# A change to a kernel

A Trainium2 kernel in raw Bass. Each change is traced through the code before it is run; then its result is given, and at the end why.

## The inputs

From the reference program:

~~~python
D_MODEL = 2048
BATCH = 1
SEQ = 256
DEPTH = 1
DEC_BATCH = 8
DEC_SEQ = 8
PAST_LEN = 2048
PAGE_SIZE = 128
NORM_EPS = 1e-6
RWKV_HEAD_DIM = 64
RWKV_WIDTH = D_MODEL // 2
RWKV_HEADS = RWKV_WIDTH // RWKV_HEAD_DIM
W_LORA = 96
A_LORA = 96
G_LORA = 256
RWKV_PROJ = 3 * RWKV_WIDTH + W_LORA + A_LORA + G_LORA
RWKV_GN_EPS = 64e-5
V_DIM = 128
MLA_WIDTH = D_MODEL - RWKV_WIDTH
MLA_HEADS = MLA_WIDTH // V_DIM
Q_LORA = 512
KV_LORA = 256
NOPE_DIM = 128
ROPE_DIM = 64
ROPE_THETA = 10000.0
MLA_SCALE = (NOPE_DIM + ROPE_DIM) ** -0.5
Q_BLOCK = 128
IN_PROJ = RWKV_PROJ + Q_LORA + KV_LORA + ROPE_DIM
MIX_WIDTH = RWKV_WIDTH + MLA_WIDTH
MEM_TOKENS = 256
MEM_HEADS = 4
MEM_HEAD_DIM = 128
MEM_WIDTH = MEM_HEADS * MEM_HEAD_DIM
MEM_SCALE = MEM_HEAD_DIM ** -0.5
N_GROUPS = 4
EXPERTS_PER_GROUP = 8
N_EXPERTS = N_GROUPS * EXPERTS_PER_GROUP
TOP_K = 2
EXPERT_FF = 512
MOE_BLOCK = 128
kernel_name = "hymba_rwkv7_mla_hmoe_step"
F32 = jnp.float32
~~~

The reference program's inputs, by name, type and shape:

~~~text
x_prompt: float32 [1, 256, 2048]
x_sample: float32 [8, 8, 2048]
mem_prompt: float32 [1, 256, 2048]
cache_kv_latent: float32 [1, 160, 128, 256]
cache_k_rope: float32 [1, 160, 128, 64]
cache_mem_k: float32 [1, 8, 256, 4, 128]
cache_mem_v: float32 [1, 8, 256, 4, 128]
state_rwkv: float32 [1, 8, 16, 64, 64]
state_rwkv_shift: float32 [1, 8, 3520]
page_table: int32 [8, 16]
ln_mix_g: float32 [1, 2048]
w_in: float32 [1, 2048, 4352]
rwkv_mu: float32 [1, 3520]
rwkv_w0: float32 [1, 1024]
rwkv_w_w2: float32 [1, 96, 1024]
rwkv_a0: float32 [1, 1024]
rwkv_w_a2: float32 [1, 96, 1024]
rwkv_w_g2: float32 [1, 256, 1024]
rwkv_k_k: float32 [1, 1024]
rwkv_k_a: float32 [1, 1024]
rwkv_r_k: float32 [1, 16, 64]
rwkv_gn_g: float32 [1, 1024]
rwkv_gn_b: float32 [1, 1024]
mla_q_norm_g: float32 [1, 512]
mla_w_qb: float32 [1, 512, 1536]
mla_kv_norm_g: float32 [1, 256]
mla_w_kvb: float32 [1, 256, 2048]
w_out: float32 [1, 2048, 2048]
ln_mem_g: float32 [1, 2048]
mem_norm_g: float32 [1, 2048]
w_mq: float32 [1, 2048, 512]
w_mk: float32 [1, 2048, 512]
w_mv: float32 [1, 2048, 512]
w_mo: float32 [1, 512, 2048]
ln_moe_g: float32 [1, 2048]
w_router_c: float32 [1, 2048, 4]
b_router_c: float32 [1, 4]
w_router_f: float32 [1, 2048, 32]
b_router_f: float32 [1, 32]
w_gate: float32 [1, 32, 2048, 512]
w_up: float32 [1, 32, 2048, 512]
w_down: float32 [1, 32, 512, 2048]
final_norm_g: float32 [2048]
~~~

## The kernel

This version passes the check below. Parts that the changes do not touch are left out, as marked.

~~~python
import math
from contextlib import ExitStack
import concourse.bass as bass
import numpy as np
from concourse import mybir
F32 = mybir.dt.float32
I32 = mybir.dt.int32
ALU = mybir.AluOpType
ACT = mybir.ActivationFunctionType
AX = mybir.AxisListType
D = 2048
DT = D // 128
SEQ, NB, ND = 256, 8, 8
TILE = (128, 128, NB * ND)
T = sum(TILE)
# ... lines 16 to 27 left out
NE = NG * EG
FF = 512
SL = 64
# ... lines 31 to 56 left out
        at, n = TABLE_AT[name]
# ... lines 58 to 94 left out
class Shared:
    def __init__(self):
        self.finished = []
    def semaphore(self, nc, name):
        self.finished.append(nc.alloc_semaphore(name))
        return self.finished[-1]
# ... lines 101 to 108 left out
        at, n = VECTOR_AT[name]
        return self.vectors[:, at:at + n]
    def table(self, name):
        at, n = TABLE_AT[name]
# ... lines 113 to 122 left out
def front_and_project(nc, d, S, outs):
    total = len(IN_TILES)
    MIXED = [s for s, (t, _, _) in enumerate(IN_TILES) if t < 28]
    with ExitStack() as ctx:
        sem = lambda n: S.semaphore(nc, "in_" + n)
        sb = lambda n, s, t=F32: ctx.enter_context(nc.sbuf_tensor(n, s, t))
        ps = lambda n: ctx.enter_context(nc.psum_tensor(n, [128, 512], F32))
        wh0 = sb("w_in_high0", [128, DT, 128], FR); x_ss = sb("x_ss", [128, 3]); x_root = sb("x_root", [128, 3]); x_inv = sb("x_inv", [128, 3])
        one_mu = sb("one_mu", [128, 28]); ends = sb("mix_ends", [128, 2, 9, 14]); one_ka = sb("one_ka", [128, HP]); neg_kk = sb("neg_kk", [128, HP])
        with nc.sbuf_tensor("x_tokens", [128, 3, D], F32) as x, nc.sbuf_tensor("vector_rows", [128, 2, 128], F32) as rows, nc.sbuf_tensor("prev_rows", [8, RPROJ], F32) as prev_rows:
# ... lines 133 to 137 left out
        last = S.st_out[0:126, 0:256]
# ... lines 139 to 144 left out
        sq, nrm, root = part(0, T), part(1, T), part(2, T)
# ... lines 146 to 160 left out
        squares = [S.xh[:, :, :].rearrange("p t n -> p (t n)")[:, D * e:D * e + D] for e in (0, 1, 0)]
# ... lines 162 to 526 left out
CHAIN = [(1, 0), (2, 3), (4, 5), (6, 7)] + [(0, 0)] * 5
# ... lines 528 to 532 left out
    both = lambda m, q, e: [((m, q, h), e) for h in range(2)]
# ... lines 534 to 544 left out
        first, second = CHAIN[c]
# ... lines 546 to 569 left out
def rwkv_heads(nc, d, S, outs, sb):
    with ExitStack() as ctx:
        sem = lambda n: S.semaphore(nc, n)
        ident = S.ident
        X_W, SOLVE_W, TMP_W = 5120, HP * 576, 3840
        names = [("cum", FULL), ("epos", HP * 336), ("bb", FULL), ("tmp", TMP_W), ("einv", FULL), ("X", X_W), ("solve", SOLVE_W), ("st_in", 2048), ("extra", 512)]
        at = {n: sum(w for _, w in names[:i]) for i, (n, _) in enumerate(names)}
        S.arena = sb("rw_arena", [128, sum(w for _, w in names)])
        S.at_X, S.at_solve = at["X"], at["solve"]
# ... lines 579 to 595 left out
        rows = {n: x[:, 0:2048].rearrange("p (m n) -> p m n", n=128) for n, x in tok.items()}
# ... lines 597 to 605 left out
        S.nn = flat("X", 0, 4096).rearrange("p (c j n) -> p c j n", c=NCH, j=HP)
        assert at["epos"] == at["cum"] + FULL and HP * 336 >= 2560 and at["tmp"] == at["bb"] + FULL and FULL + 1536 == 4096
        S.y = y = S.al
# ... lines 609 to 614 left out
        bank = [ctx.enter_context(nc.psum_tensor(f"hb{i}", [128, 512], F32)) for i in range(8)]
# ... lines 616 to 618 left out
        B = lambda n: bank[AT[n] % 8]
# ... lines 620 to 641 left out
        with nc.Block() as block:
# ... lines 643 to 708 left out
            def _(pe):
# ... lines 710 to 953 left out
                for c in range(HP + 1):
                    first, second = CHAIN[c]
# ... lines 956 to 982 left out
            def _(act):
# ... lines 984 to 1048 left out
                def squares(p):
# ... lines 1050 to 1079 left out
            def _(dve):
# ... lines 1081 to 1093 left out
                def evict(n):
# ... lines 1095 to 1100 left out
                    src, halves = B(n)[:, :], lambda x: S.table(x).rearrange("p (z t) -> p z t", z=2).unsqueeze(1).to_broadcast([128, 8, 2, CH])
# ... lines 1102 to 1188 left out
                def invert(p):
                    empty_of(dve, "A", ("gs", p))
                    dve.reciprocal(inv_g[p], inv_g[p]).then_inc(g_inverted, 1)
# ... lines 1192 to 1207 left out
                for c in range(HP + 1):
                    first, second = CHAIN[c]
# ... lines 1210 to 1232 left out
def mla_project(nc, d, S, outs):
    with ExitStack() as ctx:
        sb = lambda n, s, t=F32: ctx.enter_context(nc.sbuf_tensor(n, s, t))
        ps = lambda n, s=(128, 512): ctx.enter_context(nc.psum_tensor(n, list(s), F32))
        sem = lambda n: S.semaphore(nc, n)
# ... lines 1238 to 1242 left out
        squares = S.q_lat[:, 0, 0:6, :]
        bank = [ps(f"p_proj{i}") for i in range(4)]; p_rot = [ps("p_rot0"), ps("p_rot1")]; p_tok = [ps("p_tok0"), ps("p_tok1")]
        qb_in = [sem("qb_in_first"), sem("qb_in_rest")]; kvb_in = sem("kvb_in")
        produced = sem("q_produced"); copied = [sem("q_copied_v"), sem("q_copied_a")]; gained = sem("q_gained"); squared = sem("feature_squared"); sums_made = sem("feature_sums_made"); summed = sem("feature_summed"); rooted = sem("feature_rooted")
        inverted = sem("feature_inverted"); turned_by = sem("rope_scaled"); key_steps = sem("key_steps"); latents = sem("latents_made")
# ... lines 1248 to 1258 left out
        at = {output: k for k, output in enumerate(outputs)}
# ... lines 1260 to 1441 left out
def mla_prompt(nc, d, S):
    with ExitStack() as ctx:
        sb = lambda n, s, t=F32: ctx.enter_context(nc.sbuf_tensor(n, s, t))
        ps = lambda n, s=(128, 1024): ctx.enter_context(nc.psum_tensor(n, list(s), F32))
        sem = lambda n: S.semaphore(nc, n)
# ... lines 1447 to 1453 left out
        with nc.Block() as block:
            @block.sync
            def _(sp):
                sp.wait_ge(q_apart, 2)
                for a in range(4):
                    rows = slice(32 * a, 32 * a + 32)
# ... lines 1460 to 1462 left out
                for a in range(4):
                    rows = slice(32 * a, 32 * a + 32)
# ... lines 1465 to 1468 left out
            def _(pool):
# ... lines 1470 to 1472 left out
                last_row = pool.to_reg(NPHYS * 8 - 1)
# ... lines 1474 to 1554 left out
            def _(act):
                def exponentials(g):
# ... lines 1557 to 1560 left out
                    for x in range(4):
                        act.activation(prob[:, g % 2, x, 0:w], score[:, g % 2, x, 0:w], ACT.Exp, bias=stat[:, 1, g, x:x + 1], scale=MLA_SCALE,
                                       accum_out=stat[:, 2, g, x:x + 1]).then_inc(exped, 1)
# ... lines 1564 to 1572 left out
NBUF = 3
NCB = (KVL + ROPE) // 32
def page_buffers(nc, S, sb):
    S.lat = [sb(f"lat{i}", [128, NPG, KVL]) for i in range(NBUF)]; S.rope = [sb(f"rope{i}", [128, NPG, ROPE]) for i in range(NBUF)]
    S.key_turned = S.semaphore(nc, "k_turned")
    S.lat_in = [S.semaphore(nc, f"lat_in{i}") for i in range(NBUF)]; S.rope_in = [S.semaphore(nc, f"rope_in{i}") for i in range(NBUF)]
def first_keys(S, c):
    home, at = (S.lat[NBUF - 1], 512 * c) if c < 8 else (S.rope[NBUF - 1], 512 * (c - 8))
# ... lines 1581 to 1584 left out
def gather_pages(pool, d, S, b, last_row):
    for cache, dst, signal in ((d['cache_kv_latent'][0], S.lat, S.lat_in), (d['cache_k_rope'][0], S.rope, S.rope_in)):
        pool.indirect_dma_start(out=dst[b % NBUF][:, :, :].rearrange("p k n -> p (k n)"), out_offset=None, in_=cache.rearrange("i (r k) n -> (i r) (k n)", r=8),
                                in_offset=bass.IndirectOffsetOnAxis(ap=S.page_rows[:, b:b + 1], axis=0), bounds_check=last_row, oob_is_err=False).then_inc(signal[b % NBUF], 16)
def mla_sample(nc, d, S):
    with ExitStack() as ctx:
        sb = lambda n, s, t=F32: ctx.enter_context(nc.sbuf_tensor(n, s, t))
        ps = lambda n, s=(128, 512): ctx.enter_context(nc.psum_tensor(n, list(s), F32))
        sem = lambda n: S.semaphore(nc, n)
# ... lines 1594 to 1603 left out
        with nc.Block() as block:
# ... lines 1605 to 1609 left out
            def _(pool):
                last_row = pool.to_reg(NPHYS * 8 - 1)
# ... lines 1612 to 1766 left out
def heads_out(nc, d, S):
    w = d['w_out'][0].rearrange("(t p) n -> p t n", p=128)
    with ExitStack() as ctx:
        sem = lambda n: S.semaphore(nc, "ho_" + n)
        sb = lambda n, s, t=F32: ctx.enter_context(nc.sbuf_tensor("ho_" + n, s, t))
        ps = lambda n: ctx.enter_context(nc.psum_tensor("ho_" + n, [128, 512], F32))
# ... lines 1773 to 1856 left out
def memory_in(nc, d, S, outs):
# ... lines 1858 to 1860 left out
    with ExitStack() as ctx:
        sb = lambda n, s, t=F32: ctx.enter_context(nc.sbuf_tensor(n, s, t))
        sem = lambda n: S.semaphore(nc, "mi_" + n)
# ... lines 1864 to 1868 left out
        squares = spare[:, D:D + 4 * T]; total, part = squares[:, 0:2 * T], squares[:, 2 * T:4 * T]
        mem_k = spare[:, D + 4 * T:D + 4 * T + 1024].rearrange("p (i n) -> p i n", i=2); x_root, x_inv = (spare[:, D + 4 * T + 1024 + T * i:D + 4 * T + 1024 + T * i + T] for i in range(2))
        mem_ss = sb("mem_ss", [128, 2, 2]); mem_sum = sb("mem_sum", [128, 2]); mem_root = sb("mem_root", [128, 2]); mem_inv = sb("mem_inv", [128, 2])
        bank = [ctx.enter_context(nc.psum_tensor(f"mi_bank{i}", [128, 512], F32)) for i in range(8)]
# ... lines 1873 to 2069 left out
def memory_attend(nc, d, S):
    with ExitStack() as ctx:
        sb = lambda n, s, t=F32: ctx.enter_context(nc.sbuf_tensor(n, s, t))
        ps = lambda n, s=(128, 1024): ctx.enter_context(nc.psum_tensor(n, list(s), F32))
        sem = lambda n: S.semaphore(nc, n)
# ... lines 2075 to 2081 left out
        S.wmo_in = [sem(f"wmo_in{i}") for i in range(4)]
# ... lines 2083 to 2235 left out
STILLS = (10, 21)
RING = NE - len(STILLS)
HALF = NE // 2
def load_still(sp, d, S, g, k):
    before = sum(n for _, _, n in S.still_parts[g][:k])
    at, first, n = S.still_parts[g][k]
    sp.dma_start(at[:, FF * first:FF * first + FF * n], w_granule(d, 4 + g % 2, STILLS[g // 2])[:, FF * before:FF * before + FF * n]).then_inc(S.still_in[g], 16)
def still_tile(S, g, t):
    for at, first, n in S.still_parts[g]:
# ... lines 2245 to 2247 left out
def memory_out_and_route(nc, d, S):
    T = S.T
    with ExitStack() as ctx:
        sb = lambda n, s, t=F32: ctx.enter_context(nc.sbuf_tensor(n, s, t))
        ps = lambda n, s=(128, 512): ctx.enter_context(nc.psum_tensor(n, list(s), F32))
        sem = lambda n: S.semaphore(nc, n)
        w_out = [out_weights(S), sb("w_mo", [128, MEMH, D // 2])]
        w_router, bias, xT, ident = S.w_router, S.router_bias, S.xT, S.ident
        x2 = [S.w[4][:, 0:D], S.w[4][:, D:2 * D], S.w[5][:, 0:D]]; gains = S.w[5][:, D:2 * D]
        w_gained = sb("w_router_gained", [128, DT, NG + NE]); logitsT = sb("logits_T", [NG + NE, T])
        squares = S.tables_sb[:, TABLE_AT["centre"][0] + MEMH * T:TABLE_AT["centre"][0] + MEMH * T + 3 * 512].rearrange("p (i n) -> p i n", i=3); ss = sb("x2_ss", [128, 3, 4]); ssum = sb("x2_ssum", [128, 3]); root = sb("x2_root", [128, 3]); inv = sb("x2_inv", [128, 3]); early_root = sb("early_root", [128, 1])
# ... lines 2259 to 2267 left out
        sel = sb("sel", [128, 3, NE])
        valid = sb("valid", [128, 3])
        before = S.tables_sb[:, TABLE_W - 128:TABLE_W]
# ... lines 2271 to 2286 left out
        with nc.Block() as block:
# ... lines 2288 to 2314 left out
            def _(pool):
# ... lines 2316 to 2349 left out
                for i in range(3):
                    pool.tensor_scalar(S.row_of[:, i, :, 0], sel[:, i, :], 0.0, token[:, i:i + 1], ALU.mult, ALU.add).then_inc(rows_made, 1)
            @block.tensor
            def _(pe):
# ... lines 2354 to 2389 left out
                for i, n in enumerate(TILE):
                    for ii in range(i):
                        pe.matmul(p_pos[:, 32 * i:32 * i + 32], ones, sel[:, ii, :], start=(ii == 0), stop=False)
                    mm = pe.matmul(p_pos[:, 32 * i:32 * i + 32], before[:, :], sel[:, i, :], start=(i == 0), stop=True)
                mm.then_inc(positions, 1)
                for i in range(3):
                    mm = pe.matmul(p_count[:, 0:NE], ones, sel[:, i, :], start=(i == 0), stop=(i == 2))
                mm.then_inc(counted, 1)
                unread(p_turn[4], 1)
            @block.scalar
            def _(act):
# ... lines 2401 to 2407 left out
                def square_rows(use):
# ... lines 2409 to 2413 left out
                    act.activation(squares[0:n, i, :], p_turn[use % 5][0:n, :], ACT.Square, accum_out=ss[0:n, i, q:q + 1]).then_inc(turn_squared, 1)
# ... lines 2415 to 2422 left out
                act.activation(root[:, :], ssum[:, :], ACT.Sqrt, bias=S.eps[:, :], scale=1.0 / D).then_inc(rooted, 1)
# ... lines 2424 to 2426 left out
                act.wait_ge(inverted, 1)
                for i, n in enumerate(TILE):
# ... lines 2429 to 2432 left out
                    act.activation(S.h3[0:n, i, :, :], S.h3[0:n, i, :, :], ACT.Copy, scale=inv[0:n, i:i + 1]).then_inc(h3_scaled, 1)
            @block.vector
            def _(dve):
# ... lines 2436 to 2443 left out
                dve.tensor_tensor(w_gained[:, :, :], w_router[:, :, :], S.vec("ln_moe").unsqueeze(2).to_broadcast([128, DT, NG + NE]), ALU.mult).then_inc(gained, 1)
# ... lines 2445 to 2457 left out
                dve.tensor_reduce(ssum[:, :], ss[:, :, :], AX.X, ALU.add).then_inc(summed, 1)
                dve.wait_ge(rooted, 1)
                dve.reciprocal(inv[:, :], root[:, :]).then_inc(inverted, 1)
                dve.wait_ge(inverted, 1)
# ... lines 2462 to 2488 left out
                dve.tensor_tensor(sel[:, :, :].rearrange("p a (g e) -> p a g e", g=NG), hot4, spread(hot), ALU.mult).then_inc(sel_ready, 1)
# ... lines 2490 to 2505 left out
                step(dve.scalar_tensor_tensor(S.pos_of[:, :, 0:NE], p_pos[:, 0:96].rearrange("p (a e) -> p a e", a=3), 1.0, sel[:, :, :], ALU.add, ALU.mult))
# ... lines 2507 to 2509 left out
def experts(nc, d, S, outs, ident):
    with ExitStack() as ctx:
        sb = lambda n, s, t=F32: ctx.enter_context(nc.sbuf_tensor(n, s, t))
        ps = lambda n, s=(128, 512): ctx.enter_context(nc.psum_tensor(n, list(s), F32))
        sem = lambda n: S.semaphore(nc, n)
        sel = sb("slot_sel", [128, 3, 2 * SL]); rowf = sb("rowf", [128, 1]); weight = sb("slot_weight", [128, 1]); row = sb("row", [128, 1], I32)
        xg = sb("xg", [128, 8, 128])
        xgT = sb("xgT", [128, 8, 2, SL])
        act_g = sb("act_g", [128, FF // 2]); hid = sb("hid", [128, FF // 2])
        hidT = sb("hidT", [128, 2, 2, SL])
        y = sb("y_slots", [128, D // 2])
        w_still = sb("w_still", [128, 5 * FF])
        p_xg = ps("p_xg", (128, 1024)); p_xgT = ps("p_xgT", (128, 1024)); p_g = ps("p_g"); p_u = ps("p_u"); p_y = ps("p_y", (128, 1024))
        w = S.w
        w_free = [sem(f"w_free{g}") for g in range(6)]
        w_in = S.w_in
        sel_made = sem("sel_made"); gathered = [sem("gathered_first"), sem("gathered_last")]; rows_found = sem("rows_found")
        xg_v = sem("xg_v"); xg_a = sem("xg_a"); xgT_done = sem("xgT_done"); xgT_v = sem("xgT_v"); xgT_a = sem("xgT_a")
# ... lines 2528 to 2538 stand in the diff
            with eng.If(most < SL + 1):
                end(0)
            with eng.Else():
                with eng.Fori(1, SLOTS_MAX // SL) as r:
                    body(r)
                end(SLOTS_MAX // SL - 1)
            eng.nop()
        with nc.Block() as block:
            @block.sync
            def _(sp):
                def load(g, e, r, unused=0):
                    sp.wait_ge(w_free[g], NE * r + e - unused)
                    sp.dma_start(w[g][:, :], w_granule(d, g, e)).then_inc(w_in[g], 16)
                def body(r):
                    if not isinstance(r, int):
                        for g in range(6):
                            load(g, 0, r)
                    first = 1
                    for still in STILLS:
                        with sp.Fori(first, still) as e:
# ... lines 2559 to 2563 left out
                            load(g, still + 1, r, 1)
                        for g in range(4):
                            load(g, still + 1, r)
                        if isinstance(r, int) and first == 1:
                            most = largest(sp)
                        first = still + 2
# ... lines 2570 to 2577 stand in the diff
                S.still_parts[3].append((w_still, 0, 5))
                load_still(sp, d, S, 2, 2)
                load_still(sp, d, S, 3, 0)
                load_still(sp, d, S, 3, 1)
                def end(last):
# ... lines 2583 to 2600 stand in the diff
                def gather(b):
                    for i in range(3):
                        for h in range(2):
                            mm = pe.matmul(p_xg[SL * h:SL * h + SL, 512 * b:512 * b + 512], sel[:, i, SL * h:SL * h + SL],
                                           S.h3[:, i, 8 * h + 4 * b:8 * h + 4 * b + 4, :].rearrange("k t p -> k (t p)"),
                                           start=(i == 0), stop=(i == 2))
                    mm.then_inc(gathered[b], 1)
                def find_rows(k):
                    for i in range(3):
                        mm = pe.matmul(p_g[:, 256:260], sel[:, i, :], S.row_of[:, i, bass.ds(k, 1), :].rearrange("k e c -> k (e c)"),
                                       start=(i == 0), stop=(i == 2))
                    mm.then_inc(rows_found, 1)
                def turn_tokens(n):
                    pe.wait_ge(xg_v, n)
                    pe.wait_ge(xg_a, n)
                    for t in range(8):
                        mm = pe.transpose(p_xgT[:, 128 * t:128 * t + 128], xg[:, t, :], ident[:, :])
                    mm.then_inc(xgT_done, 1)
                def turn_hidden(n):
                    pe.wait_ge(hid_done, n)
# ... lines 2621 to 2630 stand in the diff
                            for h in range(2):
                                mm = pe.matmul(acc[SL * h:SL * h + SL, 0:FF // 2], xgT[:, t, g // 2, :], w[g][:, FF * t + FF // 2 * h:FF * t + FF // 2 * h + FF // 2],
                                               start=(g < 2 and t == 0), stop=(g >= 2 and t == 7))
                        mm.then_inc(w_free[g], 1)
                def down(g, r, e, skipped):
                    still = isinstance(e, int) and e in STILLS
                    kept = 2 * STILLS.index(e) + g if still else 0
# ... lines 2638 to 2641 left out
                    for j in range(2):
                        for b in range(2):
                            for h in range(2):
                                t = 4 * j + 2 * h + b
                                tile = still_tile(S, kept, t) if still else w[4 + g][:, 512 * t:512 * t + 512]
                                mm = pe.matmul(p_y[SL * h:SL * h + SL, 512 * b:512 * b + 512], hidT[:, j, g, :], tile,
                                               start=(g == 0 and j == 0), stop=(g == 1 and j == 1))
                    mm.then_inc(w_free[4 + g], 1)
                def body(r):
                    if isinstance(r, int):
                        pe.wait_ge(w_in[0], 16)
                        pe.matmul(p_y[:, 0:512], ident[:, :], w[0][:, 0:512], start=True, stop=True)
# ... lines 2654 to 2658 left out
                    def expert(e, skipped=0):
                        n = NE * r + e + 1
                        up(n)
# ... lines 2662 to 2671 left out
                    first = 0
                    for skipped, still in enumerate(STILLS):
                        with pe.Fori(first, still) as e:
                            expert(e, skipped)
                        expert(still)
                        if isinstance(r, int) and first == 0:
                            most = largest(pe)
                        first = still + 1
# ... lines 2680 to 2715 stand in the diff
                slot_shift = S.shift[:, 0:1]
                def select(k):
                    slots = S.slot_of[:, :].rearrange("p (q s) -> p q s", s=2)[:, bass.ds(k, SL), :].rearrange("p q s -> p (q s)")
                    for i in range(3):
                        ins = dve.tensor_scalar(sel[:, i, :], slots, slot_shift, S.pos_of[:, i, bass.ds(k, 1)], ALU.add, ALU.is_equal)
                    ins.then_inc(sel_made, 1)
                def copy_xg(n):
                    dve.wait_ge(gathered[0], n)
                    dve.tensor_copy(xg[:, 0:4, :].rearrange("p t q -> p (t q)"), p_xg[:, 0:512]).then_inc(xg_v, 1)
                def copy_rows(n):
                    dve.wait_ge(rows_found, n)
                    dve.tensor_scalar(rowf[:, :], p_g[:, 257:258], S.no_row[:, :], None, ALU.mult).then_inc(row_sum, 1)
                    dve.wait_ge(row_sum, 3 * n - 2)
                    dve.scalar_tensor_tensor(rowf[:, :], p_g[:, 256:257], S.row_base[:, :], rowf[:, :], ALU.add, ALU.subtract).then_inc(row_sum, 1)
                    dve.tensor_copy(weight[:, :], p_g[:, 258:259]).then_inc(row_sum, 1)
                def copy_xgT(n):
                    dve.wait_ge(xgT_done, n)
                    dve.tensor_copy(xgT[:, 0:4, :, :].rearrange("p t h s -> p (t h s)"), p_xgT[:, 0:512]).then_inc(xgT_v, 1)
                def hidden(n):
                    dve.wait_ge(y_free, n)
                    dve.wait_ge(row_sum, 3 * n)
                    dve.tensor_copy(row[:, :], rowf[:, :]).then_inc(row_made, 1)
                    dve.wait_ge(silu_done, n)
                    dve.scalar_tensor_tensor(hid[:, :].rearrange("s (k p) -> s p k", k=2), p_u[:, 0:FF // 2].rearrange("s (p k) -> s p k", k=2), weight[:, :],
                                             act_g[:, :].rearrange("s (p k) -> s p k", k=2), ALU.mult, ALU.mult).then_inc(hid_done, 1)
                def copy_hidT(n):
                    dve.wait_ge(hid_turned, n)
                    dve.tensor_copy(hidT[:, :, :, :].rearrange("p j h s -> p (j h s)"), p_xgT[:, 0:256]).then_inc(hidT_done, 1)
                def copy_y(n):
                    dve.wait_ge(w_free[5], n)
                    dve.tensor_copy(y[:, 0:512], p_y[:, 0:512]).then_inc(y_v, 1)
                def body(r):
                    if isinstance(r, int):
# ... lines 2749 to 2754 stand in the diff
                    copy_xg(NE * r + 1)
                    copy_rows(NE * r + 1)
                    copy_xgT(NE * r + 1)
                    def expert(e):
                        n = NE * r + e + 1
# ... lines 2760 to 2764 left out
                        copy_xgT(n + 1)
                        copy_y(n)
                    with dve.Fori(0, HALF) as e:
                        expert(e)
                    most = largest(dve) if isinstance(r, int) else None
# ... lines 2770 to 2807 stand in the diff
                def copy_xg(n):
                    act.wait_ge(gathered[1], n)
                    act.copy(xg[:, 4:8, :].rearrange("p t q -> p (t q)"), p_xg[:, 512:1024]).then_inc(xg_a, 1)
                def copy_xgT(n):
                    act.wait_ge(xgT_done, n)
                    act.copy(xgT[:, 4:8, :, :].rearrange("p t h s -> p (t h s)"), p_xgT[:, 512:1024]).then_inc(xgT_a, 1)
                def silu(n):
                    act.activation(act_g[:, :], p_g[:, 0:FF // 2], ACT.Silu).then_inc(silu_done, 1)
                def copy_y(n):
# ... lines 2817 to 2822 stand in the diff
                        silu(n)
                        copy_xg(n + 1)
                        copy_xgT(n + 1)
                        copy_y(n)
                    with act.Fori(0, HALF) as e:
                        act.wait_ge(w_free[3], NE * r + e + 1)
                        rest(NE * r + e + 1)
                    most = largest(act) if isinstance(r, int) else None
                    with act.Fori(HALF, NE - 1) as e:
# ... lines 2832 to 2855 stand in the diff
                last_row = pool.to_reg(2 * T - 1)
                pool.nop().then_inc(y_free, 1)
                def scatter(n):
                    pool.wait_ge(row_made, n)
                    pool.wait_ge(y_v, n)
                    pool.wait_ge(y_a, n)
                    pool.nop(nofuse=True)
                    pool.indirect_dma_start(out=halves, out_offset=bass.IndirectOffsetOnAxis(ap=row[:, 0:1], axis=0),
                                            in_=y[:, :], in_offset=None, bounds_check=last_row, oob_is_err=False, compute_op=ALU.add).then_inc(y_out, 16)
                    pool.wait_ge(y_out, 16 * n)
                    pool.nop().then_inc(y_free, 1)
                def body(r):
                    if not isinstance(r, int):
                        scatter(NE * r)
                    with pool.Fori(0, HALF) as e:
                        scatter(NE * r + e + 1)
                    most = largest(pool) if isinstance(r, int) else None
                    with pool.Fori(HALF, NE - 1) as e:
                        scatter(NE * r + e + 1)
# ... lines 2875 to 2880 stand in the diff
        sb = lambda n, s, t=F32: ctx.enter_context(nc.sbuf_tensor(n, s, t))
        sem = lambda n: ctx.enter_context(nc.semaphore(n))
        S = Shared()
        S.T = T
        S.x2_dram = nc.dram_tensor("x2_dram", [T, D], F32).ap()
        S.last_dram = nc.dram_tensor("last_dram", [126, 256], F32).ap()
        S.xT_dram = nc.dram_tensor("xT_dram", [128, DT * T], F32).ap()
        S.tables_sb = sb("tables_sb", [128, TABLE_W]); S.vectors = sb("vectors", [128, 256]); S.eps = sb("eps", [128, 1])
        S.ident = S.table("ident")
        S.slot_of = sb("slot_of", [128, 3 * SL]); S.no_row = sb("no_row", [128, 1]); S.row_base = sb("row_base", [128, 1]); S.row_of = sb("row_of", [128, 3, NE, 4])
        S.pos_of = sb("pos_of", [128, 3, NE + 1]); S.most = sb("most", [128, 1], I32); S.shift = sb("shift", [128, 1])
        S.shifted = sem("shifted"); S.w_in = [sem(f"w_in_e{g}") for g in range(6)]
        low = sb("low", [128, 3 * D]); S.low_row = low
        at = [0]
        def part(n, *shape):
            size = math.prod(shape)
            out = low[0:n, at[0]:at[0] + size]
            at[0] += size
            assert at[0] <= 3 * D
            return out.rearrange("p (a b) -> p a b", a=shape[0]) if len(shape) == 2 else out
        S.qa, S.kv, S.kr, S.k, S.sg, S.st_out = part(128, 4, T), part(128, 2, T), part(64, T), part(128, 8, T), part(128, 2, T), part(128, 512)
        at[0] = 0
        S.mem_kT, S.mem_v, S.mem_q = part(128, MEMH, MEM), part(128, 2, 512), part(128, MEMH, T)
        S.mem_o = S.tables_sb[:, TABLE_AT["centre"][0]:TABLE_AT["centre"][0] + MEMH * T].rearrange("p (h n) -> p h n", h=MEMH)
        S.o_lat = low[:, 0:2 * MH * T].rearrange("p (c h n) -> p c h n", c=2, h=MH)
        S.probT_s = low[:, 2 * MH * T:2 * MH * T + 1024].rearrange("p (j n) -> p j n", j=8)
        S.h3 = low[:, :].rearrange("p (i t q) -> p i t q", i=3, t=DT)
        with ExitStack() as c1:
# ... lines 2909 to 2911 left out
            with ExitStack() as c2:
# ... lines 2913 to 2915 left out
                with ExitStack() as c3:
                    sb3 = lambda n, s, t=F32: c3.enter_context(nc.sbuf_tensor(n, s, t))
                    S.xh, S.xl = sb3("x_high", [128, DT, T], FR), sb3("x_low", [128, DT, T], FR); S.raw = [sb3(f"w_in_raw{i}", [128, DT, 128]) for i in range(RAWS)]
                    S.prev = sb3("mix_prev", [128, 28, NB]); S.raw_in = [S.semaphore(nc, f"raw_in{i}") for i in range(RAWS)]
# ... lines 2920 to 2929 left out
            S.q_lat = cq.enter_context(nc.sbuf_tensor("q_lat", [128, 2, MH, T], F32))
            with ExitStack() as c2:
# ... lines 2932 to 2935 left out
                with ExitStack() as c3:
                    S.qn = c3.enter_context(nc.sbuf_tensor("qn", [128, 4, T], F32)); S.w_qb = c3.enter_context(nc.sbuf_tensor("w_qb", [128, 4, MH * (NOPE + ROPE)], F32))
                    mla_project(nc, d, S, outs)
                at = TABLE_AT["centre"][0]
                assert at + D <= TABLE_AT["cos"][0] and at + 3 * NB * 64 <= TABLE_AT["after64"][0]
                late_table = S.tables_sb[:, at:at + D]
# ... lines 2942 to 2955 left out
            memory_in(nc, d, S, outs)
            with ExitStack() as c2:
                S.mem_k_s = c2.enter_context(nc.sbuf_tensor("mem_k_s", [128, NB, 2, 512], F32))
                memory_attend(nc, d, S)
            S.w = [sb1(f"w_expert{g}", [128, 4096]) for g in range(6)]
            mix_row, x_row = S.mix[:, :, :].rearrange("p t n -> p (t n)"), S.xT[:, :, :].rearrange("p t n -> p (t n)")
            table_row = S.tables_sb[:, TABLE_AT["headsum"][0]:TABLE_W]
            S.still_parts = [[(mix_row, 0, 8)], [(x_row, 0, 5), (x_row, 5, 2), (x_row, 7, 1)], [(mix_row, 8, 2), (x_row, 8, 2), (table_row, 0, 4)], [(table_row, 4, 3)]]
# ... lines 2964 to 2971 stand in the diff
def kernel(**inputs):
    import concourse.bacc as _bacc
    from concourse.bass_utils import run_bass_kernel_spmd as _run
    nc = _bacc.Bacc("TRN2", target_bir_lowering=False, num_devices=1)
    arrays, d = {}, {}
    for name, value in list(inputs.items()) + [("tables", tables())]:
        a = np.ascontiguousarray(value)
        arrays[f"in_{name}_dram"] = a
        d[name] = nc.dram_tensor(f"in_{name}_dram", a.shape, mybir.dt.from_np(a.dtype), kind="ExternalInput").ap()
    outs = [nc.dram_tensor(f"out_{i}_dram", shape, F32, kind="ExternalOutput").ap() for i, shape in enumerate(OUTPUTS)]
    build(nc, d, outs)
    results = _run(nc, [arrays], core_ids=[0]).results[0]
    return tuple(results[f"out_{i}_dram"] for i in range(len(OUTPUTS)))
~~~

## The check

Each version is built for the chip and then run in the instruction-level simulator with its race detector on. The run must end, and the outputs must be finite and agree with the reference within bounds. A version can fail by a data race, a semaphore race, a deadlock, NaN or inf, wrong values, a read of memory that it has not written, or a refusal by the build. The simulator fills memory that was never written with NaN and refuses most reads of bytes that still belong to an earlier tile.

## Change 1, to the kernel above

~~~diff
--- before.py
+++ after.py
@@ -2528,11 +2528,14 @@
         gate_up = sem("gate_up"); silu_done = sem("silu_done"); hid_done = sem("hid_done"); hid_turned = sem("hid_turned")
         hidT_done = sem("hidT_done"); y_done = sem("y_done"); y_v = sem("y_v"); y_a = sem("y_a"); y_out = sem("y_out"); y_free = sem("y_free")
         halves = S.x2_dram.rearrange("t (h n) -> (t h) n", h=2)
-        row_sum = sem("row_sum"); row_made = sem("row_made"); sel_turned = sem("sel_turned"); scattered = sem("scattered"); last_added = sem("last_added"); y_kept = sem("y_kept")
-        selT = xg[:, 0:3, :]; into = [(p_xgT[:, 0:512], p_xgT[:, 512:1024], p_xg[:, 0:512], p_xg[:, 512:1024]), (p_g, p_u, p_y[:, 0:512], p_y[:, 512:1024])]
-        into.append((p_xgT[:, 0:512], p_xgT[:, 512:1024])); pair_sum = p_xg[:, 0:1]; pairs_summed = sem("final_pairs_summed")
-        ss = sb("final_ss", [128, 3, 4]); x = S.final_x; squares = S.w[1][:, 0:D]; out = [S.w[3][:, 0:D], S.w[4][:, 0:D], S.w[5][:, 0:D // 2]]
-        squared = sem("final_squared"); root = sem("final_root"); inverted = sem("final_inverted"); ready = sem("out_ready"); stored = sem("stored")
+        row_sum = sem("row_sum"); row_made = sem("row_made"); y_kept = sem("y_kept")
+        g_rows = xg[:, :, :].rearrange("p t q -> p (t q)"); g_in = sem("final_g_in"); ones_set = sem("final_ones"); g_spread = sem("final_g_spread"); g_kept = sem("final_g_kept"); g_folded = sem("final_g_folded"); g_times = sem("final_g_times")
+        g_parts = {1: [(64, 512, 256, p_u[:, 256:512])], 3: [(0, 0, 512, p_xg[:, 0:512]), (0, 512, 512, p_xg[:, 512:1024]), (64, 0, 512, p_xgT[:, 512:1024]), (64, 768, 256, p_g[:, 256:512])]}
+        ss = sb("final_ss", [128, 4, 4]); x = S.final_x; g_full, g_fold, slot_x = S.final_g; xs_in = sem("final_slots_in"); slot_added = sem("final_slot_added"); index = sb("final_index", [128, 1], I32); indexed = sem("final_indexed")
+        squares = [S.w[1][:, 0:D], S.w[1][:, 0:D], S.w[1][:, 0:D // 2], S.w[1][:, D:D + D // 2]]; out = [S.w[3][:, 0:D], S.w[0][:, 0:D], S.w[2][:, 0:D // 2], S.w[2][:, D // 2:D]]
+        pair_sum = [None, None, p_u[:, 0:1], p_u[:, 1:2]]; pairs_summed = sem("final_pairs_summed")
+        squared = sem("final_squared"); root = sem("final_root"); inverted = sem("final_inverted"); ready = sem("out_ready"); second_ready = sem("out_second_ready")
+        stored = [sem("prompt_stored"), sem("samples_stored")]; slots_stored = sem("slots_stored")
         largest = lambda eng: eng.value_load(S.most[0:1, 0:1], min_val=1, max_val=SLOTS_MAX)
         def rounds(eng, body, end):
             most = body(0)
@@ -2570,8 +2573,6 @@
                     with sp.Fori(first, NE) as e:
                         for g in range(6):
                             load(g, e, r)
-                    for g in range(4):
-                        sp.wait_ge(w_free[g], NE * r + NE)
                     sp.nop(nofuse=True)
                     if isinstance(r, int):
                         return most
@@ -2583,18 +2584,19 @@
                     sp.wait_ge(w_free[5], NE * last + STILLS[-1] + 1)
                     sp.wait_ge(y_kept, 1)
                     for i in range(2):
-                        sp.dma_start(S.final_x[i], S.x2_dram[128 * i:128 * i + 128, :]).then_inc(S.final_in[i], 16)
+                        sp.dma_start(x[i], S.x2_dram[128 * i:128 * i + 128, :]).then_inc(S.final_in[i], 16)
                     for h in range(2):
-                        sp.dma_start(S.final_x[2][64 * h:64 * h + 64, :], S.x2_dram[SEQ:T, D // 2 * h:D // 2 * h + D // 2]).then_inc(S.final_in[2], 16)
-                    sp.dma_start(S.final_g, d['final_norm_g'].unsqueeze(0).to_broadcast([128, D])).then_inc(S.final_g_in, 16)
+                        sp.dma_start(x[2][64 * h:64 * h + 64, :], S.x2_dram[SEQ:T, D // 2 * h:D // 2 * h + D // 2]).then_inc(S.final_in[2], 16)
+                    sp.wait_ge(ready, 1)
+                    sp.dma_start(outs[0][0, 0:128, :], out[0]).then_inc(stored[0], 16)
+                    sp.wait_ge(ready, 2)
                     for h in range(2):
-                        sp.dma_start(S.final_g_halves[64 * h:64 * h + 64, :], d['final_norm_g'][D // 2 * h:D // 2 * h + D // 2].unsqueeze(0).to_broadcast([64, D // 2])).then_inc(S.final_g_in, 16)
-                    for i in range(2):
-                        sp.wait_ge(ready, i + 1)
-                        sp.dma_start(outs[0][0, 128 * i:128 * i + 128, :], out[i]).then_inc(stored, 16)
-                    sp.wait_ge(ready, 3)
-                    sp.dma_start(outs[1].rearrange("b t n -> (b t) n")[:, 0:D // 2], out[2][0:64, :]).then_inc(stored, 16)
-                    sp.wait_ge(stored, 64)
+                        sp.dma_start(outs[1].rearrange("b t n -> (b t) n")[:, D // 2 * h:D // 2 * h + D // 2], out[2][64 * h:64 * h + 64, :]).then_inc(stored[1], 16)
+                    sp.wait_ge(second_ready, 1)
+                    sp.dma_start(outs[0][0, 128:256, :], out[1]).then_inc(stored[0], 16)
+                    for kind in range(2):
+                        sp.wait_ge(stored[kind], 32)
+                    sp.wait_ge(slots_stored, 32)
                 rounds(sp, body, end)
             @block.tensor
             def _(pe):
@@ -2621,10 +2623,18 @@
                     for j in range(2):
                         mm = pe.transpose(p_xgT[:, 128 * j:128 * j + 128], hid[:, 128 * j:128 * j + 128], ident[:, :])
                     mm.then_inc(hid_turned, 1)
-                def up(n):
+                def spread_gain(n, g):
+                    pe.wait_ge(g_in, 32 * n)
+                    pe.wait_ge(ones_set, n)
+                    for at, first, width, bank in g_parts[g]:
+                        mm = pe.matmul(bank, sel[at:at + 1, 0, :], g_rows[at:at + 1, first:first + width], start=True, stop=True)
+                    mm.then_inc(g_spread, 1)
+                def up(n, last=None):
                     pe.wait_ge(xgT_v, n)
                     pe.wait_ge(xgT_a, n)
                     for g in range(4):
+                        if last is not None and g in g_parts:
+                            spread_gain(last, g)
                         pe.wait_ge(w_in[g], 16 * n)
                         acc = (p_g, p_u)[g % 2]
                         for t in range(8):
@@ -2680,36 +2690,23 @@
                     with pe.Fori(first, NE - 1) as e:
                         expert(e, len(STILLS))
                     n = NE * r + NE
-                    for i in range(3):
-                        mm = pe.transpose(p_xg[:, 128 * i:128 * i + 128], sel[:, i, :], ident[:, :])
-                    mm.then_inc(sel_turned, 1)
-                    up(n)
+                    up(n, r + 1)
                     turn_hidden(n)
                     pe.wait_ge(hidT_done, n)
                     pe.wait_ge(y_free, n)
                     down(0, r, NE - 1, len(STILLS))
                     down(1, r, NE - 1, len(STILLS))
-                    pe.wait_ge(y_v, n)
-                    pe.wait_ge(y_a, n)
                     pe.nop(nofuse=True)
                     if isinstance(r, int):
                         return most
                 def end(last):
-                    for i in range(2):
-                        for b in range(2):
-                            for h in range(2):
-                                hh = slice(SL * h, SL * h + SL)
-                                pe.matmul(into[i][2 * b + h][:, :], selT[hh, i, :], y[hh, 512 * b:512 * b + 512], start=True, stop=True).then_inc(scattered, 1)
-                    for b in range(2):
-                        pe.wait_ge(last_added, 1 + b)
+                    pe.wait_ge(hid_done, NE * (last + 1))
+                    for i in (2, 3):
+                        pe.wait_ge(squared, i + 1)
                         for h in range(2):
-                            hh = slice(SL * h, SL * h + SL)
-                            pe.matmul(into[2][b][hh, :], selT[hh, 2, 0:64], y[hh, 512 * b:512 * b + 512], start=True, stop=True).then_inc(scattered, 1)
-                    pe.wait_ge(squared, 3)
-                    for h in range(2):
-                        for k in range(2):
-                            ins = pe.matmul(pair_sum[64 * h:64 * h + 64, :], ident[:, 64 * k:64 * k + 64], ss[:, 2, 0:1], start=(k == 0), stop=(k == 1))
-                    ins.then_inc(pairs_summed, 1)
+                            for k in range(2):
+                                ins = pe.matmul(pair_sum[i][64 * h:64 * h + 64, :], ident[:, 64 * k:64 * k + 64], ss[:, i, 0:1], start=(k == 0), stop=(k == 1))
+                        ins.then_inc(pairs_summed, 1)
                 rounds(pe, body, end)
             @block.vector
             def _(dve):
@@ -2749,6 +2746,7 @@
                         dve.memset(S.shift[:, :], 0.0).then_inc(S.shifted, 1)
                         dve.wait_ge(S.shifted, 1)
                     else:
+                        copy_y(NE * r)
                         dve.tensor_scalar(S.shift[:, :], S.shift[:, :], float(SL), None, ALU.add).then_inc(S.shifted, 1)
                         dve.wait_ge(S.shifted, r + 1)
                     select(0)
@@ -2770,38 +2768,48 @@
                     with dve.Fori(HALF, NE - 1) as e:
                         expert(e)
                     n = NE * r + NE
-                    dve.wait_ge(sel_turned, r + 1)
-                    dve.tensor_copy(selT.rearrange("p i q -> p (i q)"), p_xg[:, 0:384])
+                    dve.memset(sel[:, 0, :], 1.0).then_inc(ones_set, 1)
                     hidden(n)
                     copy_hidT(n)
-                    copy_y(n)
                     return most
-                def add_last(i):
-                    dve.wait_ge(S.final_in[i], 16)
+                def keep_gain(last):
+                    dve.wait_ge(w_free[5], NE * last + STILLS[-1] + 1)
+                    dve.wait_ge(g_spread, 2 * last + 2)
+                    dve.tensor_copy(g_full[:, 0:1024], p_xg[:, :]).then_inc(g_kept, 1)
+                def index_samples():
+                    dve.tensor_scalar(rowf[:, :], rowf[:, :], float(2 * SEQ), float(4 * T), ALU.is_lt, ALU.mult).then_inc(indexed, 1)
+                    dve.wait_ge(indexed, 1)
+                    dve.tensor_copy(index[:, :], rowf[:, :]).then_inc(indexed, 1)
+                    dve.wait_ge(indexed, 2)
+                    dve.tensor_tensor(index[:, :], index[:, :], row[:, :], ALU.add).then_inc(indexed, 1)
+                    dve.wait_ge(indexed, 3)
+                    dve.tensor_scalar(index[:, :], index[:, :], -2 * SEQ, None, ALU.add).then_inc(indexed, 1)
+                def add_slots(last):
+                    dve.wait_ge(xs_in, 16)
+                    dve.wait_ge(w_free[5], NE * (last + 1))
                     for b in range(2):
-                        for h in range(2):
-                            dve.wait_ge(scattered, 4 * i + 2 * b + h + 1)
-                            o = x[i][:, 1024 * h + 512 * b:1024 * h + 512 * b + 512]
-                            dve.tensor_tensor(o, o, into[i][2 * b + h][:, :], ALU.add).then_inc(last_added, 1)
-                def add_halves():
-                    dve.wait_ge(S.final_in[2], 32)
-                    for b in range(2):
-                        dve.wait_ge(scattered, 8 + 2 * b + 2)
-                        o = x[2][:, 512 * b:512 * b + 512]
-                        dve.tensor_tensor(o, o, into[2][b], ALU.add).then_inc(last_added, 1)
-                def scale(i):
+                        o = slot_x[:, 512 * b:512 * b + 512]
+                        dve.tensor_tensor(o, o, p_y[:, 512 * b:512 * b + 512], ALU.add).then_inc(slot_added, 1)
+                def invert(i):
                     dve.wait_ge(root, i + 1)
                     dve.reciprocal(ss[:, i, 2:3], ss[:, i, 1:2]).then_inc(inverted, 1)
+                def scale(i, rows, gain):
+                    invert(i)
                     dve.wait_ge(inverted, i + 1)
-                    dve.wait_ge(S.final_g_in, 48)
-                    dve.scalar_tensor_tensor(out[i], x[i], ss[:, i, 2:3], S.final_g if i < 2 else S.final_g_halves, ALU.mult, ALU.mult).then_inc(ready, 1)
+                    dve.scalar_tensor_tensor(out[i], rows, ss[:, i, 2:3], gain, ALU.mult, ALU.mult).then_inc(ready, 1)
                 def end(last):
-                    add_last(0)
-                    add_last(1)
-                    add_halves()
-                    scale(0)
-                    scale(1)
-                    scale(2)
+                    keep_gain(last)
+                    index_samples()
+                    dve.wait_ge(g_kept, 4)
+                    for h in range(2):
+                        dve.tensor_copy(g_fold[64 * h:64 * h + 64, :], g_full[64 * h:64 * h + 64, D // 2 * h:D // 2 * h + D // 2]).then_inc(g_folded, 1)
+                    scale(0, x[0], g_full)
+                    add_slots(last)
+                    dve.wait_ge(g_folded, 2)
+                    invert(1)
+                    scale(2, x[2], g_fold)
+                    dve.wait_ge(slot_added, 2)
+                    scale(3, slot_x, g_fold)
                 rounds(dve, body, end)
             @block.scalar
             def _(act):
@@ -2817,6 +2825,8 @@
                     act.wait_ge(w_free[5], n)
                     act.copy(y[:, 512:1024], p_y[:, 512:1024]).then_inc(y_a, 1)
                 def body(r):
+                    if not isinstance(r, int):
+                        copy_y(NE * r)
                     copy_xg(NE * r + 1)
                     copy_xgT(NE * r + 1)
                     def rest(n):
@@ -2832,24 +2842,40 @@
                         act.wait_ge(w_free[3], NE * r + e + 1)
                         rest(NE * r + e + 1)
                     n = NE * r + NE
+                    act.wait_ge(xgT_done, n)
+                    for h in range(2):
+                        act.dma_start(g_rows[64 * h:64 * h + 1, :], d['final_norm_g'].unsqueeze(0)[:, D // 2 * h:D // 2 * h + D // 2]).then_inc(g_in, 16)
                     act.wait_ge(w_free[3], n)
                     silu(n)
                     act.activation(ss[:, 0, 3:4], S.eps[:, :], ACT.Sqrt)
-                    copy_y(n)
                     return most
                 def end(last):
-                    for i in range(3):
-                        act.wait_ge(last_added, (4, 8, 10)[i])
-                        if i:
-                            act.wait_ge(squared, i)
-                        act.activation(squares[:, 0:x[i].shape[-1]], x[i], ACT.Square, accum_out=ss[:, i, 0:1]).then_inc(squared, 1)
+                    act.wait_ge(w_free[5], NE * last + STILLS[-1] + 1)
+                    act.wait_ge(g_spread, 2 * last + 2)
+                    act.copy(g_full[:, 1024:1536], p_xgT[:, 512:1024]).then_inc(g_kept, 1)
+                    act.copy(g_full[:, 1792:2048], p_g[:, 256:512]).then_inc(g_kept, 1)
+                    act.wait_ge(hid_done, NE * (last + 1))
+                    act.copy(g_full[:, 1536:1792], p_u[:, 256:512]).then_inc(g_kept, 1)
+                    def square_root(i, rows):
+                        act.activation(squares[i], rows, ACT.Square, accum_out=ss[:, i, 0:1]).then_inc(squared, 1)
                         if i < 2:
                             act.wait_ge(squared, i + 1)
                         else:
-                            act.wait_ge(pairs_summed, 1)
-                        act.activation(ss[:, i, 1:2], ss[:, i, 0:1] if i < 2 else pair_sum, ACT.Sqrt, bias=S.eps[:, :], scale=1.0 / D).then_inc(root, 1)
-                    act.wait_ge(ready, 3)
-                    act.dma_start(outs[1].rearrange("b t n -> (b t) n")[:, D // 2:D], out[2][64:128, :]).then_inc(stored, 16)
+                            act.wait_ge(pairs_summed, i - 1)
+                        act.activation(ss[:, i, 1:2], ss[:, i, 0:1] if i < 2 else pair_sum[i], ACT.Sqrt, bias=S.eps[:, :], scale=1.0 / D).then_inc(root, 1)
+                    act.wait_ge(S.final_in[0], 16)
+                    square_root(0, x[0])
+                    act.wait_ge(S.final_in[1], 16)
+                    act.wait_ge(squared, 1)
+                    square_root(1, x[1])
+                    act.wait_ge(S.final_in[2], 32)
+                    act.wait_ge(squared, 2)
+                    square_root(2, x[2])
+                    act.wait_ge(g_times, 1)
+                    act.wait_ge(inverted, 2)
+                    act.activation(out[1], out[1], ACT.Copy, scale=ss[:, 1, 2:3]).then_inc(second_ready, 1)
+                    act.wait_ge(slot_added, 2)
+                    square_root(3, slot_x)
                 rounds(act, body, end)
             @block.gpsimd
             def _(pool):
@@ -2875,6 +2901,25 @@
                     return most
                 def end(last):
                     pool.nop().then_inc(y_kept, 1)
+                    pool.wait_ge(w_free[5], NE * last + STILLS[-1] + 1)
+                    pool.wait_ge(row_made, NE * (last + 1))
+                    pool.indirect_dma_start(out=slot_x, out_offset=None, in_=halves, in_offset=bass.IndirectOffsetOnAxis(ap=row[:, 0:1], axis=0),
+                                            bounds_check=last_row, oob_is_err=False).then_inc(xs_in, 16)
+                    pool.wait_ge(xs_in, 16)
+                    pool.wait_ge(g_kept, 4)
+                    pool.wait_ge(w_free[3], NE * (last + 1))
+                    pool.wait_ge(S.final_in[1], 16)
+                    pool.tensor_tensor(out[1], x[1], g_full, ALU.mult).then_inc(g_times, 1)
+                    last_prompt, last_sample = pool.to_reg(2 * SEQ - 1), pool.to_reg(2 * NB * ND - 1)
+                    pool.wait_ge(g_times, 1)
+                    pool.wait_ge(ready, 3)
+                    pool.wait_ge(indexed, 4)
+                    pool.wait_ge(stored[1], 32)
+                    pool.indirect_dma_start(out=outs[1].rearrange("b t (h n) -> (b t h) n", h=2), out_offset=bass.IndirectOffsetOnAxis(ap=index[:, 0:1], axis=0),
+                                            in_=out[3], in_offset=None, bounds_check=last_sample, oob_is_err=False).then_inc(slots_stored, 16)
+                    pool.wait_ge(stored[0], 32)
+                    pool.indirect_dma_start(out=outs[0].rearrange("o s (h n) -> (o s h) n", h=2), out_offset=bass.IndirectOffsetOnAxis(ap=row[:, 0:1], axis=0),
+                                            in_=out[3], in_offset=None, bounds_check=last_prompt, oob_is_err=False).then_inc(slots_stored, 16)
                 rounds(pool, body, end)
 def build(nc, d, outs):
     with ExitStack() as ctx:
@@ -2964,8 +3009,8 @@
             S.still_in = [sem(f"w_still_in{g}") for g in range(4)]
             memory_out_and_route(nc, d, S)
             S.final_x = [mix_row[:, 0:D], mix_row[:, D:2 * D], mix_row[:, 2 * D:2 * D + D // 2]]
-            S.final_g = x_row[:, 0:D]; S.final_g_halves = x_row[:, D:D + D // 2]
-            S.final_g_in = S.semaphore(nc, "final_g_in"); S.final_in = [S.semaphore(nc, f"final_in{i}") for i in range(3)]
+            S.final_g = [x_row[:, 0:D], x_row[:, D:D + D // 2], x_row[:, D + D // 2:2 * D]]
+            S.final_in = [S.semaphore(nc, f"final_in{i}") for i in range(3)]
             experts(nc, d, S, outs, S.ident)
 OUTPUTS = [(1, SEQ, D), (NB, ND, D), (1, 1, SEQ, KVL), (1, 1, SEQ, ROPE), (1, 1, MEM, MEMH, 128), (1, 1, MEM, MEMH, 128), (1, 1, 2 * HP, HD, HD),
            (1, 1, RPROJ), (1, NB, ND, KVL), (1, NB, ND, ROPE), (1, NB, 2 * HP, HD, HD), (1, NB, RPROJ)]
~~~

### Trace

1. Hunks in order.
   - Declarations: `selT`, `into` and the `scattered` and `last_added` semaphores go. `g_rows` (a view of `xg`), `g_parts`, `index`, `slot_x` and 13 semaphores arrive. `ss` becomes [128,4,4], and `out` moves to w[3], w[0] and two 1024-column pieces of w[2].
   - sp: the `w_free[0..3]` waits and gain loads go, and stores split over `stored[0..1]`.
   - PE: `spread_gain` enters the last `up`. The sel transposes and the y waits go.
   - DVE: `copy_y(NE*r)` moves to the next round. Added are `memset(sel[:,0,:])`, `keep_gain`, `index_samples` and `add_slots`.
   - ACT: gain DMAs into `g_rows`, gain copies, four root calls.
   - Pool: row gather, a multiply, two indirect stores.
   - build: `x_row` splits at 0, 2048 and 3072.

2. Gain DMA. `act.wait_ge(xgT_done, n)` with n=32(r+1) precedes writes to `xg` rows 0 and 64. Does anything still read `xg`? Its last readers are the eight transposes that raise `xgT_done`. PE reads after `g_in` 32(r+1): 32 in round 0, 64 in round 1. Each wait needs the full sum of both DMAs, and round 1's DMAs follow PE work issued after round 0's wait. `copy_xg(NE*r+1)` overwrites `xg` only after `gathered`, a later PE increment than the spreads. Matmuls complete in order, which orders it.

3. The memset of `sel[:,0,:]`. The last reads are gather and find_rows for n=32. The DVE's last `expert` has n=31 and ends with `copy_xgT(32)`, which waits for the transposes behind the gather. The line with its `copy_rows(32)` is left out. `hidden(32)` waits `row_sum` 96, so three row copies per expert must occur. PE waits `ones_set` r+1. Next round, `select(0)` rewrites sel after `copy_y(NE*r)` has waited `w_free[5]` at 32r, which is behind the spreads.

4. Do spreads disturb accumulations? At g=1, `p_u[:,256:512]` is written with start before g=1's own start. That start clears bits, not data, over the bank, so the gain stays. At g=3, p_g columns 256:512 get a start after p_g's group stopped at g=2, t=7; columns 0:256 keep their values. The p_u group is open then, but no g=3 part targets p_u. Row results in p_g 256:259 were copied before `ones_set`.

5. Bank traffic. The p_xg banks were read by copies signalled by `xg_v` and `xg_a`. p_xgT's upper bank was read by ACT before `xgT_a`. turn_hidden uses columns 0:256, the lower bank. ACT reads p_u's gain only after `hid_done`, so it does not meet `hidden` on the DVE. The K=1 pieces at rows 0 and 64 go to different banks, so two row tiles do not share one.

6. Gain layout. Row 0 holds g[0:1024] and row 64 holds g[1024:2048]. The parts are p_xg = g[0:1024], p_xgT upper = 1024:1536, p_u = 1536:1792 (offset 512), p_g = 1792:2048 (offset 768). The copies write these ranges. `g_kept` is 1+3=4. The fold takes columns 0:1024 for rows 0..63 and 1024:2048 for rows 64..127, matching the halves in `x[2]`.

7. Deferred `copy_y`. In round 1 the DVE and ACT wait `w_free[5]`>=32, reached by PE after `y_free`>=32. y_free is 1 plus 31 scatters, and Pool makes scatter(31) in its second loop. Pool then does scatter(32), whose y_v and y_a come from the moved copies. PE's first down of round 1 needs y_free 33, so p_y is not overwritten early. No cycle. In the last round nobody copies y for the last expert; `add_slots` reads p_y after `w_free[5]` 32(last+1).

8. Reused SBUF. sp no longer waits for w_free[0..3]. Who guards w[0..3]? ACT waited `w_free[3]` n before silu; DVE's `hidden` waits `silu_done`; Pool waits `w_free[3]` directly. The PE order covers w[0..2] too. `x_row` and `mix_row` hold still weights: sp, DVE, ACT and Pool each wait for `w_free[5]` 32*last+22, the count after expert 21.

9. Slot rows. Pool's gather follows its own `y_out` waits, so x2 is settled. Empty slots have a row above 639 and are skipped; do they hold NaN? `x_row` is 16*320=5120 columns and its ten still tiles cover 5120, so columns 3072:4096 are written, finite weights. The skipped results are also not stored.
   Index: prompt rows become row+1280-512>=768, beyond 127; sample rows 512..639 become 0..127; empty rows, at least 640, become at least 128. The first store therefore takes only samples. The second bounds at 511 and takes only prompts. The value of `no_row` is set in left-out lines, but the bounds check on 639 already needs it above that.

10. Same-engine reads on the DVE. `index_samples` reads `row` with no `row_made` wait. The copy into row precedes `hid`; `copy_hidT` waits `hid_turned`, which follows `hid_done`, so the row write is complete. The rowf and index steps wait `indexed` 1, 2, 3, and Pool waits 4. g_full is read after `g_kept` 4.

11. Final chain. ACT: squared 1, root 1; squared 2, root 2; squared 3, then pairs_summed 1, root 3; after slot_added 2, squared 4, pairs_summed 2, root 4. DVE: scale(0) makes ready 1, `invert(1)` makes inverted 2, scale(2) makes ready 2, scale(3) makes ready 3. sp stores out[0] at 1 and out[2] at 2, out[1] at second_ready. Pool's multiply needs g_kept 4 and final_in[1] 16, neither behind Pool's later waits. Pool's stores wait ready 3, then `stored[1]` 32 and `stored[0]` 32, so base rows land before slot rows overwrite them. PE writes p_u column 1 after squared 4, behind ACT's read of column 0. The ladder has no cycle, and every shared count is awaited in full.

12. Squares: regions 0..2 share w[1] and each waits the previous `squared`; region 3 is apart. `pair_sum` adds partitions q and 64+q, the two halves of one slot's token.

13. Legality. Pool's tensor_tensor and DMAs use SBUF and DRAM only. The int32 `tensor_scalar` takes the immediate -512; values stay small and exact if no_row is modest. `pool.to_reg` is traced in both branches; how it treats constants is not printed. Net semaphores are +8; the total cannot be formed. SBUF growth is a few bytes.

14. Weighing: no step found a fault. The riskiest access is the gain spread into banks still in use, closed by `ones_set`, `xg_v`/`xg_a` and the g_parts bank choice. Next is the overwrite of output rows, closed by the `stored` waits. Residual risk lies in the register constants, the semaphore total and left-out lines. The forecast is that it passes.

Verdict before the run: it passes the check (chance of passing: 77 in 100).

### Result

The version passed the check. It also gave the right result on a Trainium2 chip.

## Why change 1 passed

A near version failed with a data race:

~~~text
PsumBankConflict: PSUM bank conflict (core 0): PE WRITE(p_xgT) and the earlier Activation READ(p_xgT) both use PSUM bank 2, partitions 0-31, and nothing orders them: the earlier instruction is Activation instruction #741 and engine PE is only synchronized with Activation instructions through #739.
Prior Instruction I-13463 : ACT TensorCopy wait:S[final_g_spread]>=1 out=[dt.float32@xT_again_set+1536:[[5120, 128], [1, 256]]] in=[dt.float32@p_xgT_set+256:[[1024, 128], [1, 256]]] 
[cut]
~~~

From that version to this one (the hunks that bear on the fault; 3 others are left out):

~~~diff
--- before.py
+++ after.py
@@ -2531,5 +2531,5 @@
         row_sum = sem("row_sum"); row_made = sem("row_made"); y_kept = sem("y_kept")
         g_rows = xg[:, :, :].rearrange("p t q -> p (t q)"); g_in = sem("final_g_in"); ones_set = sem("final_ones"); g_spread = sem("final_g_spread"); g_kept = sem("final_g_kept"); g_folded = sem("final_g_folded"); g_times = sem("final_g_times")
-        g_parts = [(0, 0, 512, p_xg[:, 0:512]), (0, 512, 512, p_xg[:, 512:1024]), (64, 0, 512, p_xgT[:, 512:1024]), (64, 512, 256, p_xgT[:, 256:512]), (64, 768, 256, p_g[:, 256:512])]
+        g_parts = {1: [(64, 512, 256, p_u[:, 256:512])], 3: [(0, 0, 512, p_xg[:, 0:512]), (0, 512, 512, p_xg[:, 512:1024]), (64, 0, 512, p_xgT[:, 512:1024]), (64, 768, 256, p_g[:, 256:512])]}
         ss = sb("final_ss", [128, 4, 4]); x = S.final_x; g_full, g_fold, slot_x = S.final_g; xs_in = sem("final_slots_in"); slot_added = sem("final_slot_added"); index = sb("final_index", [128, 1], I32); indexed = sem("final_indexed")
         squares = [S.w[1][:, 0:D], S.w[1][:, 0:D], S.w[1][:, 0:D // 2], S.w[1][:, D:D + D // 2]]; out = [S.w[3][:, 0:D], S.w[0][:, 0:D], S.w[2][:, 0:D // 2], S.w[2][:, D // 2:D]]
@@ -2624,8 +2624,8 @@
                         mm = pe.transpose(p_xgT[:, 128 * j:128 * j + 128], hid[:, 128 * j:128 * j + 128], ident[:, :])
                     mm.then_inc(hid_turned, 1)
-                def spread_gain(n):
+                def spread_gain(n, g):
                     pe.wait_ge(g_in, 32 * n)
                     pe.wait_ge(ones_set, n)
-                    for at, first, width, bank in g_parts:
+                    for at, first, width, bank in g_parts[g]:
                         mm = pe.matmul(bank, sel[at:at + 1, 0, :], g_rows[at:at + 1, first:first + width], start=True, stop=True)
                     mm.then_inc(g_spread, 1)
@@ -2634,6 +2634,6 @@
                     pe.wait_ge(xgT_a, n)
                     for g in range(4):
-                        if g == 3 and last is not None:
-                            spread_gain(last)
+                        if last is not None and g in g_parts:
+                            spread_gain(last, g)
                         pe.wait_ge(w_in[g], 16 * n)
                         acc = (p_g, p_u)[g % 2]
@@ -2850,8 +2852,9 @@
                 def end(last):
                     act.wait_ge(w_free[5], NE * last + STILLS[-1] + 1)
-                    act.wait_ge(g_spread, last + 1)
-                    act.copy(g_full[:, 1536:1792], p_xgT[:, 256:512])
+                    act.wait_ge(g_spread, 2 * last + 2)
                     act.copy(g_full[:, 1024:1536], p_xgT[:, 512:1024]).then_inc(g_kept, 1)
                     act.copy(g_full[:, 1792:2048], p_g[:, 256:512]).then_inc(g_kept, 1)
+                    act.wait_ge(hid_done, NE * (last + 1))
+                    act.copy(g_full[:, 1536:1792], p_u[:, 256:512]).then_inc(g_kept, 1)
                     def square_root(i, rows):
                         act.activation(squares[i], rows, ACT.Square, accum_out=ss[:, i, 0:1]).then_inc(squared, 1)
~~~

The easiest place to break is where the gain waits in PSUM between `spread_gain` and the ACT copies in `end`. After the spread, PE still runs `turn_hidden(n)`, which transposes into `p_xgT[:, 0:256]`, the lower bank.

The near version also put a gain piece there, `(64, 512, 256, p_xgT[:, 256:512])`, and ACT copied it after `final_g_spread>=1`. `turn_hidden` waits only for `hid_done`. That orders PE behind the last `silu`, likely #739, but not behind the later copy, #741. The message names the ACT read of `p_xgT` at +256 and a PE write to `p_xgT` in bank 2; the write is likely a `turn_hidden` transpose.

Here that piece is `(64, 512, 256, p_u[:, 256:512])`, spread at g=1. The start of g=1's own group clears bits, not data (a skill-page rule). ACT reads it after `act.wait_ge(hid_done, NE * (last + 1))`, so the DVE read of `p_u` in `hidden` is over. PE's next write to that bank, `pair_sum`, waits for `squared` 3, later on ACT's FIFO queue. The remaining `p_xgT` piece is in the upper bank.

The deciding rule, from the message and the PSUM page: accesses by two engines to one bank and quadrant need an order, even at disjoint columns.

The trace in hindsight. The forecast was right. Step 5 decided it: `turn_hidden` keeps to the lower bank, and ACT's `p_u` read waits for `hid_done`. Step 4 closed the accumulation side.

Step 3 is false where it says the last `expert` "ends with `copy_xgT(32)`": `copy_y(n)`, here `copy_y(31)`, follows it. The memset is still behind the transposes.

Step 3 rested on the left-out `copy_rows(32)` line, step 9 on the left-out value of `no_row`, and step 13 on unseen `to_reg` behaviour and an unformed semaphore total. The pass settles that the build accepts the registers and semaphores, and that the output was right for these inputs. It does not show which rounds ran.

To carry over. When a result is parked in PSUM for another engine to read later, list every later read or write of that whole bank by an engine other than the reader, at other columns too, and find the wait that orders each one against the read.
